# Expert-weight streaming: each item load split into two half-slot DMAs with their own landing semaphores

A Trainium2 kernel in raw Bass, reviewed for correctness before it was run.

## The reference

~~~python
import jax, jax.numpy as jnp
from jax import lax
import numpy as np
D_MODEL = 1024
BATCH = 1
SEQ = 128
DEPTH = 2
DEC_BATCH = 1
DEC_SEQ = 128
PAST_LEN = 128
GRID_W = 64
N_BRANCH = 4
BR_W = D_MODEL // N_BRANCH
MLA_HEADS = 4
MLA_NOPE = 64
MLA_ROPE = 32
MLA_QK = MLA_NOPE + MLA_ROPE
MLA_V = BR_W // MLA_HEADS
MLA_Q_LORA = 256
MLA_KV_LORA = 128
SC_W = BR_W
SC_K = 3
NA_HEADS = 4
NA_HD = BR_W // NA_HEADS
NA_W = NA_HEADS * NA_HD
NA_WIN_R = 8
NA_WIN_C = 16
CF_W = BR_W
CF_K = 31
D_FF = 3584
N_EXPERTS = 8
TOP_K = 2
D_FF_E = 3584
N_DENSE = (DEPTH + 1) // 2
N_MOE = DEPTH // 2
ROPE_THETA = 10000.0
EPS = 1e-6
Q_BLOCK = 128
DENSE_SWEEP_KEYS = 2048
_S1 = MLA_Q_LORA
_S2 = _S1 + MLA_KV_LORA + MLA_ROPE
_S3 = _S2 + 3 * SC_W
_S4 = _S3 + 3 * NA_W
_S5 = _S4 + 2 * CF_W
IN_COLS = _S5 + N_BRANCH * D_MODEL
IN_SPLITS = (_S1, _S2, _S3, _S4, _S5)
kernel_name = 'hybrid_diffusion_mla_natten_conv_step'
def rmsnorm(x, g):
    xf = x.astype(jnp.float32)
    y = xf * lax.rsqrt(jnp.mean(xf * xf, axis=-1, keepdims=True) + EPS)
    return (y * g.astype(jnp.float32)).astype(x.dtype)
def layernorm(x, g, b):
    xf = x.astype(jnp.float32)
    mu = jnp.mean(xf, axis=-1, keepdims=True)
    var = jnp.mean(jnp.square(xf - mu), axis=-1, keepdims=True)
    y = (xf - mu) * lax.rsqrt(var + EPS)
    return (y * g.astype(jnp.float32) + b.astype(jnp.float32)).astype(x.dtype)
def dwconv(x, w):
    K = w.shape[0]
    return lax.conv_general_dilated(x, w[:, None, :].astype(x.dtype), window_strides=(1,),
                                    padding=[(K // 2, K // 2)], dimension_numbers=('NWC', 'WIO', 'NWC'),
                                    feature_group_count=x.shape[-1])
def axial_rope(x):
    S = x.shape[1]
    half = MLA_ROPE // 2
    nf = half // 2
    t = jnp.arange(S)
    inv = ROPE_THETA ** (-jnp.arange(nf, dtype=jnp.float32) / nf)
    def rot(xa, pos):
        ang = pos.astype(jnp.float32)[:, None] * inv[None, :]
        cos = jnp.cos(ang)[None, :, None, :].astype(x.dtype)
        sin = jnp.sin(ang)[None, :, None, :].astype(x.dtype)
        x1, x2 = xa[..., :nf], xa[..., nf:]
        return jnp.concatenate([x1 * cos - x2 * sin, x1 * sin + x2 * cos], axis=-1)
    return jnp.concatenate([rot(x[..., :half], t // GRID_W), rot(x[..., half:], t % GRID_W)], axis=-1)
def rope_tail(x):
    return jnp.concatenate([x[..., :MLA_NOPE], axial_rope(x[..., MLA_NOPE:])], axis=-1)
def _attn(q, k, v, scale):
    s = jnp.einsum('bqhd,bkhd->bhqk', q, k, preferred_element_type=jnp.float32) * scale
    p = jax.nn.softmax(s, axis=-1).astype(v.dtype)
    return jnp.einsum('bhqk,bkhd->bqhd', p, v)
def dense_attention(q, k, v, scale):
    Bn, Sq, H, dq = q.shape
    if k.shape[1] < DENSE_SWEEP_KEYS or Sq % Q_BLOCK:
        return _attn(q, k, v, scale)
    qb = jnp.moveaxis(q.reshape(Bn, Sq // Q_BLOCK, Q_BLOCK, H, dq), 1, 0)
    ob = lax.map(lambda qi: _attn(qi, k, v, scale), qb)
    return jnp.moveaxis(ob, 0, 1).reshape(Bn, Sq, H, v.shape[-1])
def mla_keys_values(ckv, kpe, w_ukv, g_k):
    Bn, L, _ = ckv.shape
    kv = (ckv @ w_ukv).reshape(Bn, L, MLA_HEADS, MLA_NOPE + MLA_V)
    k_pe = jnp.broadcast_to(kpe[:, :, None, :], (Bn, L, MLA_HEADS, MLA_ROPE))
    k = rmsnorm(jnp.concatenate([kv[..., :MLA_NOPE], k_pe], axis=-1), g_k)
    return k, kv[..., MLA_NOPE:]
def neighbourhood_attention(q, k, v, k_ctx, v_ctx, rpb):
    Bn, S, H, dh = q.shape
    R = S // GRID_W
    wr = min(NA_WIN_R, R)
    scale = dh ** -0.5
    qg = q.reshape(Bn, R, GRID_W, H, dh)
    kg = k.reshape(Bn, R, GRID_W, H, dh)
    vg = v.reshape(Bn, R, GRID_W, H, dh)
    rows = jnp.arange(R)
    row_idx = jnp.clip(rows - wr // 2, 0, R - wr)[:, None] + jnp.arange(wr)[None, :]
    k_rows = kg[:, row_idx]
    v_rows = vg[:, row_idx]
    cols = jnp.arange(GRID_W)
    col_start = jnp.clip(cols - NA_WIN_C // 2, 0, GRID_W - NA_WIN_C)
    col_ok = (cols[None, :] >= col_start[:, None]) & (cols[None, :] < col_start[:, None] + NA_WIN_C)
    dr = row_idx - rows[:, None]
    dc = jnp.clip(cols[None, :] - cols[:, None], -(NA_WIN_C - 1), NA_WIN_C - 1)
    bias = rpb[:, dr[:, None, :, None] + (NA_WIN_R - 1), dc[None, :, None, :] + (NA_WIN_C - 1)]
    s_loc = jnp.einsum('brchd,brikhd->bhrcik', qg, k_rows, preferred_element_type=jnp.float32) * scale
    s_loc = jnp.where(col_ok[:, None, :], s_loc + bias[None].astype(jnp.float32), -jnp.inf)
    s_ctx = jnp.einsum('brchd,blhd->bhrcl', qg, k_ctx, preferred_element_type=jnp.float32) * scale
    n_loc = wr * GRID_W
    s = jnp.concatenate([s_loc.reshape(Bn, H, R, GRID_W, n_loc), s_ctx], axis=-1)
    p = jax.nn.softmax(s, axis=-1).astype(v.dtype)
    p_loc = p[..., :n_loc].reshape(Bn, H, R, GRID_W, wr, GRID_W)
    o = (jnp.einsum('bhrcik,brikhd->brchd', p_loc, v_rows)
         + jnp.einsum('bhrcl,blhd->brchd', p[..., n_loc:], v_ctx))
    return o.reshape(Bn, S, H * dh)
def swiglu(h, w_g, w_u, w_d):
    return (jax.nn.silu(h @ w_g) * (h @ w_u)) @ w_d
def moe_swiglu(h, w_router, w_g, w_u, w_d):
    shp = h.shape
    t = h.reshape(-1, D_MODEL)
    logits = (t @ w_router).astype(jnp.float32)
    top_v, top_i = lax.top_k(logits, TOP_K)
    top_w = jax.nn.softmax(top_v, axis=-1)
    gate = jnp.sum(jax.nn.one_hot(top_i, N_EXPERTS, dtype=jnp.float32) * top_w[..., None], axis=1).astype(h.dtype)
    out = jnp.zeros_like(t)
    for e in range(N_EXPERTS):
        out = out + gate[:, e:e + 1] * swiglu(t, w_g[e], w_u[e], w_d[e])
    return out.reshape(shp)
def trunk_layer(x, cvec, l, P, ctx):
    latent = ctx is not None
    Bn, S, _ = x.shape
    mod = (jax.nn.silu(cvec) @ P['w_ada'][l] + P['b_ada'][l]).reshape(cvec.shape[0], 1, 6, D_MODEL)
    shift1, scale1, gate1, shift2, scale2, gate2 = (mod[:, :, i] for i in range(6))
    h = rmsnorm(x, P['g_norm1'][l]) * (1 + scale1) + shift1
    p_qa, p_kva, p_sc, p_na, p_cf, p_gate = jnp.split(h @ P['w_in'][l], IN_SPLITS, axis=-1)
    q = rmsnorm(p_qa, P['g_qa'][l]) @ P['w_uq'][l]
    q = rmsnorm(q.reshape(Bn, S, MLA_HEADS, MLA_QK), P['g_mla_q'][l])
    ckv = rmsnorm(p_kva[..., :MLA_KV_LORA], P['g_kva'][l])
    kpe = p_kva[..., MLA_KV_LORA:]
    k, v = mla_keys_values(ckv, kpe, P['w_ukv'][l], P['g_mla_k'][l])
    if latent:
        q = rope_tail(q)
        k = rope_tail(k)
        k_c, v_c = mla_keys_values(ctx[0], ctx[1], P['w_ukv'][l], P['g_mla_k'][l])
        k = jnp.concatenate([k_c, k], axis=1)
        v = jnp.concatenate([v_c, v], axis=1)
    o_a = dense_attention(q, k, v, MLA_QK ** -0.5).reshape(Bn, S, MLA_HEADS * MLA_V)
    b_g, c_g, xv = jnp.split(p_sc, 3, axis=-1)
    o_b = b_g * dwconv(c_g * xv, P['sc_w'][l])
    q_na, k_na, v_na = (z.reshape(Bn, S, NA_HEADS, NA_HD) for z in jnp.split(p_na, 3, axis=-1))
    q_na = rmsnorm(q_na, P['g_na_q'][l])
    k_na = rmsnorm(k_na, P['g_na_k'][l])
    if latent:
        o_c = neighbourhood_attention(q_na, k_na, v_na, ctx[2], ctx[3], P['na_rpb'][l])
    else:
        o_c = dense_attention(q_na, k_na, v_na, NA_HD ** -0.5).reshape(Bn, S, NA_W)
    a_cf, b_cf = jnp.split(p_cf, 2, axis=-1)
    u = dwconv(a_cf * jax.nn.sigmoid(b_cf), P['cf_w'][l]) + P['cf_b'][l]
    o_d = jax.nn.silu(layernorm(u, P['cf_ln_g'][l], P['cf_ln_b'][l]))
    branches = jnp.stack([o_a, o_b, o_c, o_d], axis=2)
    proj = jnp.einsum('bsnc,ncd->bsnd', branches, P['w_br'][l])
    gates = jax.nn.sigmoid(p_gate.reshape(Bn, S, N_BRANCH, D_MODEL))
    x = x + gate1 * (jnp.sum(gates * proj, axis=2) @ P['w_o'][l])
    h2 = rmsnorm(x, P['g_norm2'][l]) * (1 + scale2) + shift2
    if l % 2 == 0:
        j = l // 2
        f = swiglu(h2, P['w_ff_gate'][j], P['w_ff_up'][j], P['w_ff_down'][j])
    else:
        j = l // 2
        f = moe_swiglu(h2, P['w_router'][j], P['w_e_gate'][j], P['w_e_up'][j], P['w_e_down'][j])
    x = x + gate2 * f
    if latent:
        return x, None
    return x, (ckv, kpe, k_na, v_na)
def setup_inputs(seed: int = 0) -> dict:
    key = jax.random.key(seed)
    ks = iter(jax.random.split(key, 48))
    def nrm(shape, scale=1.0):
        return jax.random.normal(next(ks), shape, jnp.float32) * scale
    def gain(shape):
        return 1.0 + nrm(shape, 0.02)
    D = D_MODEL
    return {
        'x_prompt': nrm((BATCH, SEQ, D)),
        'x_sample': nrm((DEC_BATCH, DEC_SEQ, D)),
        'cache_mla_ckv': nrm((DEC_BATCH, DEPTH, PAST_LEN, MLA_KV_LORA)),
        'cache_mla_kpe': nrm((DEC_BATCH, DEPTH, PAST_LEN, MLA_ROPE)),
        'cache_na_k': nrm((DEC_BATCH, DEPTH, PAST_LEN, NA_HEADS, NA_HD)),
        'cache_na_v': nrm((DEC_BATCH, DEPTH, PAST_LEN, NA_HEADS, NA_HD)),
        'c': nrm((DEC_BATCH, D)),
        'c_ctx': nrm((D,)),
        'w_ada': nrm((DEPTH, D, 6 * D), D ** -0.5),
        'b_ada': nrm((DEPTH, 6 * D), 0.01),
        'g_norm1': gain((DEPTH, D)),
        'w_in': nrm((DEPTH, D, IN_COLS), D ** -0.5),
        'g_qa': gain((DEPTH, MLA_Q_LORA)),
        'w_uq': nrm((DEPTH, MLA_Q_LORA, MLA_HEADS * MLA_QK), MLA_Q_LORA ** -0.5),
        'g_kva': gain((DEPTH, MLA_KV_LORA)),
        'w_ukv': nrm((DEPTH, MLA_KV_LORA, MLA_HEADS * (MLA_NOPE + MLA_V)), MLA_KV_LORA ** -0.5),
        'g_mla_q': gain((DEPTH, MLA_QK)),
        'g_mla_k': gain((DEPTH, MLA_QK)),
        'sc_w': nrm((DEPTH, SC_K, SC_W), SC_K ** -0.5),
        'g_na_q': gain((DEPTH, NA_HD)),
        'g_na_k': gain((DEPTH, NA_HD)),
        'na_rpb': nrm((DEPTH, NA_HEADS, 2 * NA_WIN_R - 1, 2 * NA_WIN_C - 1), 0.1),
        'cf_w': nrm((DEPTH, CF_K, CF_W), CF_K ** -0.5),
        'cf_b': nrm((DEPTH, CF_W), 0.01),
        'cf_ln_g': gain((DEPTH, CF_W)),
        'cf_ln_b': nrm((DEPTH, CF_W), 0.01),
        'w_br': nrm((DEPTH, N_BRANCH, BR_W, D), BR_W ** -0.5),
        'w_o': nrm((DEPTH, D, D), D ** -0.5),
        'g_norm2': gain((DEPTH, D)),
        'w_ff_gate': nrm((N_DENSE, D, D_FF), D ** -0.5),
        'w_ff_up': nrm((N_DENSE, D, D_FF), D ** -0.5),
        'w_ff_down': nrm((N_DENSE, D_FF, D), D_FF ** -0.5),
        'w_router': nrm((N_MOE, D, N_EXPERTS), D ** -0.5),
        'w_e_gate': nrm((N_MOE, N_EXPERTS, D, D_FF_E), D ** -0.5),
        'w_e_up': nrm((N_MOE, N_EXPERTS, D, D_FF_E), D ** -0.5),
        'w_e_down': nrm((N_MOE, N_EXPERTS, D_FF_E, D), D_FF_E ** -0.5),
    }
def reference(x_prompt, x_sample, cache_mla_ckv, cache_mla_kpe, cache_na_k, cache_na_v, c, c_ctx,
              w_ada, b_ada, g_norm1, w_in, g_qa, w_uq, g_kva, w_ukv, g_mla_q, g_mla_k, sc_w,
              g_na_q, g_na_k, na_rpb, cf_w, cf_b, cf_ln_g, cf_ln_b, w_br, w_o, g_norm2,
              w_ff_gate, w_ff_up, w_ff_down, w_router, w_e_gate, w_e_up, w_e_down):
    P = dict(w_ada=w_ada, b_ada=b_ada, g_norm1=g_norm1, w_in=w_in, g_qa=g_qa, w_uq=w_uq, g_kva=g_kva,
             w_ukv=w_ukv, g_mla_q=g_mla_q, g_mla_k=g_mla_k, sc_w=sc_w, g_na_q=g_na_q, g_na_k=g_na_k,
             na_rpb=na_rpb, cf_w=cf_w, cf_b=cf_b, cf_ln_g=cf_ln_g, cf_ln_b=cf_ln_b, w_br=w_br, w_o=w_o,
             g_norm2=g_norm2, w_ff_gate=w_ff_gate, w_ff_up=w_ff_up, w_ff_down=w_ff_down,
             w_router=w_router, w_e_gate=w_e_gate, w_e_up=w_e_up, w_e_down=w_e_down)
    y_prompt = x_prompt
    cvec_ctx = c_ctx[None, :]
    ckv_l, kpe_l, nak_l, nav_l = [], [], [], []
    for l in range(DEPTH):
        y_prompt, st = trunk_layer(y_prompt, cvec_ctx, l, P, None)
        ckv_l.append(st[0])
        kpe_l.append(st[1])
        nak_l.append(st[2])
        nav_l.append(st[3])
    new_mla_ckv = jnp.stack(ckv_l, axis=1)
    new_mla_kpe = jnp.stack(kpe_l, axis=1)
    new_na_k = jnp.stack(nak_l, axis=1)
    new_na_v = jnp.stack(nav_l, axis=1)
    y_sample = x_sample
    for l in range(DEPTH):
        y_sample, _ = trunk_layer(y_sample, c, l, P,
                                  (cache_mla_ckv[:, l], cache_mla_kpe[:, l], cache_na_k[:, l], cache_na_v[:, l]))
    return (y_prompt, y_sample, new_mla_ckv, new_mla_kpe, new_na_k, new_na_v)
_drawn_inputs = setup_inputs
def setup_inputs(seed=0):
    import zlib
    import numpy as np
    out = dict(_drawn_inputs(seed))
    spreads = {}
    factors = {'g_qa': 8.0,
     'g_kva': 2.867,
     'g_mla_q': 4.3,
     'g_mla_k': 8.0,
     'g_na_q': 8.0,
     'g_na_k': 2.995,
     'na_rpb': 4.227,
     'cf_b': 5.4,
     'cf_ln_g': 2.781,
     'cf_ln_b': 5.595}
    for name, (base, spread) in spreads.items():
        noise = np.random.default_rng([zlib.crc32(name.encode()), seed]).standard_normal(out[name].shape)
        drawn = base * np.exp(spread * noise) if base else spread * noise
        out[name] = __import__('jax').numpy.asarray(drawn.astype(out[name].dtype))
    for name, factor in factors.items():
        out[name] = (out[name] * factor).astype(out[name].dtype)
    return out
~~~

## The kernel before

This version passed the check below.

Parts that the change does not touch are left out, as marked.

~~~python
import concourse.bass as bass
from concourse import mybir
from contextlib import ExitStack
F32 = mybir.dt.float32
F32R = mybir.dt.float32r
I32 = mybir.dt.int32
ALU = mybir.AluOpType
ACT = mybir.ActivationFunctionType
AX = mybir.AxisListType
P = 128
D = 1024
KT = D // P
TOK = 128
NT = 2 * TOK
DEPTH = 2
GRID_W = 64
HEADS = 4
QL, KVL, ROPE, NOPE = 256, 128, 32, 64
QK = NOPE + ROPE
HD = 64
BW = 256
CFK, SCK = 31, 3
DFF = 3584
CHUNKS = DFF // 512
NEXP = 8
CAP = 128
OVER = 512 // (CAP + 1)
ITEMS = NEXP + OVER
EPS = 1e-6
RAW = 3
HALF = 2048
PIECE = HALF // 2
PIECES = 4
C_QA, C_SC, C_NA, C_CF, C_GATE = 0, 416, 1184, 1952, 2464
V_N1, V_N2, V_QA, V_CFB, V_LNG, V_LNB, V_SC, V_CF = 0, 8, 16, 18, 20, 22, 24, 30
V_ROWS = V_CF + 2 * CFK
K_ID, K_UP, K_IOTA, K_MASK, K_FLIP = 0, 128, 256, 384, 512
K_COS, K_SIN, K_FOLD, K_BEFORE, K_EXP, K_LEFT = 640, 656, 672, 674, 738, 746
K_COLS = 754
M_TOK, M_SC, M_CF, M_GATE, M_BR, M_O, M_HALVES = 0, 5, 8, 10, 26, 30, 34
def ffn_order():
    order = []
    for c in range(CHUNKS):
        order += [("gate", c), ("up", c)]
        if c:
            order.append(("down", c - 1))
    order.append(("down", CHUNKS - 1))
    return order
FFN = ffn_order()
FFN_HALVES = 2 * len(FFN)
FFN_PIECES = 2 * FFN_HALVES
I_SCATTER = {2: [(0, 5), (1, 6)], 4: [(2, 7), (3, 5)]}
I_TURN = 6
I_SELECT = 20
I_GATHER = 2 * FFN.index(("up", CHUNKS - 1)) + 1
MIXER = [("tok", 0, 2), ("na_qk", 0, 2), ("na_v", 0, 1), ("sc", 0, 2), ("sc", 1, 1), ("cf", 0, 2)] \
    + [("gates", c, 2) for c in range(8)] + [("branch", c, 2) for c in range(2)] + [("out", c, 2) for c in range(2)]
ADA_FIRST = 4
ADA_MIX = {21: (4,), 23: (5,), 25: (6,), 29: (7, 8), 31: (9, 10), 33: (11,)}
def plan_slots():
    slots = [("ada", 0, c, 2) for c in range(ADA_FIRST)]
    for l in range(DEPTH):
# ... lines 63 to 68 left out
        if l == 0:
            ada = 0
            for kind, c in FFN:
                slots.append((kind, 0, c, 2))
                if (kind == "up" and c) or (kind == "down" and c < CHUNKS - 1):
# ... lines 74 to 76 left out
SLOTS = plan_slots()
SLOT_OF = []
FIRST_HALF = []
ROLE = []
MIX, FF, ADA = [[], []], [], [[], []]
for _s, (_kind, _l, _i, _n) in enumerate(SLOTS):
    FIRST_HALF.append(len(SLOT_OF))
    for _h in range(_n):
        _phase, _halves = ("ada", ADA[_l]) if _kind == "ada" else \
            ("ff", FF) if _kind in ("gate", "up", "down") else ("mix", MIX[_l])
        ROLE.append((_phase, _l, len(_halves)))
        _halves.append(len(SLOT_OF))
        SLOT_OF.append((_s, _h))
HALVES = len(SLOT_OF)
X_STAT, X_ROOT, V_TURN = 5, 7, [3, 6]
# ... lines 92 to 94 left out
def tasks_at(H, c_):
    def late(done):
        return done >= 0 and ROLE[done][0] != "ada" and ROLE[done + 1][0] == "ada" and ROLE[done] != ("mix", 0, M_O + 3)
    done = H - 2 + c_
    return [done] if done >= 0 and late(done) != bool(c_) else []
def norm_before(H):
    phase, l, n = ROLE[H]
    return None if n or phase == "ada" else 2 * l + (phase == "ff")
def build(nc, x_prompt, x_sample, cache_mla_ckv, cache_mla_kpe, cache_na_k, cache_na_v, c, c_ctx,
          w_ada, b_ada, g_norm1, w_in, g_qa, w_uq, g_kva, w_ukv, g_mla_q, g_mla_k, sc_w,
          g_na_q, g_na_k, na_rpb, cf_w, cf_b, cf_ln_g, cf_ln_b, w_br, w_o, g_norm2,
          w_ff_gate, w_ff_up, w_ff_down, w_router, w_e_gate, w_e_up, w_e_down, shape_consts,
          y_prompt, y_sample, new_ckv, new_kpe, new_na_k, new_na_v):
    with ExitStack() as ctx:
        def sb(name, shape, dt=F32):
            return ctx.enter_context(nc.sbuf_tensor(name, shape, dt))
        def sem(name):
            return ctx.enter_context(nc.semaphore(name))
        raw = sb("raw", [P, RAW, 2 * HALF])
        whi = sb("whi", [P, PIECES, PIECE], F32R)
        wlo = sb("wlo", [P, PIECES, PIECE], F32R)
# ... lines 116 to 124 left out
        KV = sb("KV", [P, 3, 512])
        QT = sb("QT", [P, 2, HEADS, TOK])
# ... lines 127 to 149 left out
        ps = ctx.enter_context(nc.psum_tensor("ps", [P, 8, 512], F32))
# ... lines 151 to 162 left out
        y_tok = big[:, 2048:3072]
        sel = big[:, 3072:3328].rearrange("p (t s) -> p t s", t=2)
        selg = big[:, 3328:3584].rearrange("p (t s) -> p t s", t=2)
        selT = big[:, 3584:3840]
        arow = qk[0:4, 0:1024].rearrange("p (a n) -> p a n", a=2)
        Q = qk[:, 0:768].rearrange("p (g h d) -> p g h d", g=2, h=HEADS)
        Kn = qk[:, 768:1920].rearrange("p (s h d) -> p s h d", s=3, h=HEADS)
        heads_sq = qk[:, 768:1536]
        Pr = qk[:, 0:1536].rearrange("p (s h d) -> p s h d", s=3, h=HEADS)
        QTf = QT[:, :, :, :].rearrange("p g h t -> p (g h t)")
        KTf = KTt[:, :, :, :].rearrange("p s h t -> p (s h t)")
        qaT = QTf[:, 0:512].rearrange("p (a t) -> p a t", a=2)
        ckvT = KTf[:, 0:384]
        sbias = KV[:, 0, :]
        O = tokA[:, :, 0:256]
        ckc = qk[:, 1536:1664]
        kpc = small[:, 128:160]
        nakc = KV[:, 1, 0:256]
        navc = KV[:, 1, 256:512]
        ropet = big[:, 1024:1536].rearrange("p (a n) -> p a n", a=8)
        hank = KV[:, 2, :].rearrange("p (h k) -> p h k", h=HEADS)
        na_sq = big[:, 0:1024].rearrange("p (g d) -> p g d", g=2)
        ln_sq = QTf[:, 0:512]
        ln_sd = QTf[:, 512:768]
        wr = qk[:, 0:64].rearrange("p (k e) -> p k e", k=KT)
        lg = qk[:, 64:80].rearrange("p (g e) -> p g e", g=2)
        lg2 = qk[:, 80:96].rearrange("p (g e) -> p g e", g=2)
        oh1 = qk[:, 96:112].rearrange("p (g e) -> p g e", g=2)
        oh2 = qk[:, 112:128].rearrange("p (g e) -> p g e", g=2)
        tmp = qk[:, 128:144].rearrange("p (g e) -> p g e", g=2)
        tq = qk[:, 144:160]
        ov = qk[:, 168:176]
        rank = qk[:, 176:184]
        mask = qk[:, 1010:1026].rearrange("p (g e) -> p g e", g=2)
        ohk = qk[:, 184:184 + 8 * OVER].rearrange("p (k e) -> p k e", k=OVER)
        w64 = qk[:, 300:364].rearrange("p (a e) -> p a e", a=8)
        tab = qk[:, 400:400 + 6 * (ITEMS + 1)].rearrange("p (q t i) -> p q t i", q=3, t=2)
        wide = qk[:, 600:600 + 16 * OVER].rearrange("p (t k e) -> p t k e", t=2, k=OVER)
        eidx = qk[:, 900:900 + OVER + 2]
        stage = qk[:, 1000:1006].rearrange("p (q t) -> p q t", q=3)
        raw_landed = [sem(f"raw_landed{i}") for i in range(RAW)]
        (hi_piece, lo_piece, piece_used, consts_in, x_in, cond_in, vrow_in, small_in,
         nacache_in, cache_in, router_in, setup, pool_pow, dve_link, cond_turned, cond_th, cond_ready, cond_hi,
         cond_lo, v_turned, v_kept, x_turned, x_kept, ada_kept, ada_folded, mod_kept,
         sq_done, stat_done, ms_done, sd_done, hF_done, h_hi, h_lo, drained, xv_read,
         proj_read, pair_sum, merged_f, merged_hi, merged_lo, wo_read) = map(sem, (
             "hi_piece lo_piece piece_used consts_in x_in cond_in vrow_in small_in "
             "nacache_in cache_in router_in setup pool_pow dve_link cond_turned cond_th cond_ready cond_hi "
             "cond_lo v_turned v_kept x_turned x_kept ada_kept ada_folded mod_kept "
             "sq_done stat_done ms_done sd_done hF_done h_hi h_lo drained xv_read "
             "proj_read pair_sum merged_f merged_hi merged_lo wo_read").split())
        (stats_in, squared, qa_normed, na_ready, hank_in, bias_turned, bias_kept, latent_turned, latent_kept,
         qkv_done, qkv_kept, qk_ready, heads_turned, heads_kept, scores_done, max_done, exp_done,
         probs_turned, probs_kept, o_done, o_scaled, o_turned, o_hi, o_lo, b_ready, b_hi, b_lo, cf_used,
         conv_v, conv_ready, ln_sum, ln_sq_done, ln_sqsum, ln_ms, ln_sdone, ln_z, ln_th, ln_o, d_hi, d_lo,
         stored) = map(sem, (
             "stats_in squared qa_normed na_ready hank_in bias_turned bias_kept latent_turned latent_kept "
             "qkv_done qkv_kept qk_ready heads_turned heads_kept scores_done max_done exp_done "
             "probs_turned probs_kept o_done o_scaled o_turned o_hi o_lo b_ready b_hi b_lo cf_used "
             "conv_v conv_ready ln_sum ln_sq_done ln_sqsum ln_ms ln_sdone ln_z ln_th ln_o d_hi d_lo "
             "stored").split())
        (ff_act_done, ff_hid_done, ff_hi, ff_lo, ff_read, lg_done, h2_turned, h2_kept,
         mask_done, pos_done, tab_done, staged, sel_done, selT_t, selT_kept, xe_t, xe_hi, xe_lo,
         e_act, e_hid, e_turn, e_hi, e_lo, y_kept, sc_fill, moe_done, fin_t, fin_kept, pair_exp, item_added,
         y_cleared, sum_cleared, y_stored) = map(sem, (
             "ff_act_done ff_hid_done ff_hi ff_lo ff_read lg_done h2_turned h2_kept "
             "mask_done pos_done tab_done staged sel_done selT_t selT_kept xe_t xe_hi xe_lo "
             "e_act e_hid e_turn e_hi e_lo y_kept "
             "sc_fill moe_done fin_t fin_kept pair_exp item_added y_cleared sum_cleared y_stored").split())
        def cols(w, l, a, n):
            return w[l, :, a:a + n].rearrange("(k p) n -> p k n", p=P)
        def slot_parts(kind, l, i):
            if kind == "ada":
                return (8, 512), cols(w_ada, l, 512 * i, 512)
            if kind == "tok":
                return (8, 416), cols(w_in, l, C_QA, 416)
            if kind == "na_qk":
                return (8, 512), cols(w_in, l, C_NA, 512)
            if kind == "na_v":
                return (8, 256), cols(w_in, l, C_NA + 512, 256)
            if kind == "sc":
                return (8, 256 if i else 512), cols(w_in, l, C_SC + 512 * i, 256 if i else 512)
            if kind == "cf":
# ... lines 246 to 250 left out
            if kind == "out":
                return (8, 512), cols(w_o, l, 512 * i, 512)
            if kind == "gate":
                return (8, 512), cols(w_ff_gate, 0, 512 * i, 512)
            if kind == "up":
                return (8, 512), cols(w_ff_up, 0, 512 * i, 512)
            return (4, 1024), w_ff_down[0, 512 * i:512 * i + 512, :].rearrange("(k p) n -> p k n", p=P)
        def piece_views(kind, i, h, c_, raw_slot, buf, item=False):
            width = {"tok": 416, "na_v": 256, "down": 1024}.get(kind, 256 if kind == "sc" and i else 512)
            depth = 4 if kind == "down" else 8
            whole = raw[:, raw_slot, 0:depth * width].rearrange("p (k n) -> p k n", k=depth)
            n = 2 * h + c_
            if kind == "down":
                k, w, part = 1, 1024, whole[:, n:n + 1, :]
            elif kind in ("ada", "tok", "na_qk") or item:
                k, w, part = 2, width, whole[:, 2 * n:2 * n + 2, :]
            else:
                k, w, part = 8, P, whole[:, :, P * n:P * n + P]
            return (part,) + tuple(x[:, buf, 0:k * w].rearrange("p (k n) -> p k n", k=k) for x in (whi, wlo))
        def piece(H, c_):
            s, h = SLOT_OF[H]
            kind, _, i, _ = SLOTS[s]
            return piece_views(kind, i, h, c_, s % RAW, (2 * H + c_) % PIECES)
        def item_piece(hh, c_):
            kind, _ = FFN[hh // 2]
            return piece_views(kind, 0, hh % 2, c_, (len(SLOTS) + hh // 2) % RAW,
                               (2 * (HALVES + hh) + c_) % PIECES, item=True)
        def filled(l, f):
            return 2 * (MIX[l][1 if f < 2 else 3 if f < 4 else f] + 1)
        def ada_banks(l, c_):
            if l:
                return c_ % 2, 2 + c_ % 2
            return 2 * ((7, 4, 5, 6)[c_] if c_ < ADA_FIRST else 4 if c_ % 2 else 7,)
        def vector_bank(m):
            return (1, 2, 5, 6)[m]
        def ff_used(kind, ch):
            return 2 * (FF[2 * FFN.index((kind, ch)) + 1] + 1)
        block = ctx.enter_context(nc.Block())
        @block.sync
        def _(sp):
            sp.dma_start(consts[:, :], shape_consts).then_inc(consts_in, 16)
            sp.dma_start(vrow[0:8, :], c_ctx.rearrange("(k p) -> k p", p=P)).then_inc(cond_in, 16)
            sp.dma_start(vrow[8:16, :], c[0].rearrange("(k p) -> k p", p=P)).then_inc(cond_in, 16)
            for s, (kind, l, i, n) in enumerate(SLOTS):
                (k, w), src = slot_parts(kind, l, i)
                if s >= RAW:
                    sp.wait_ge(lo_piece, 2 * (FIRST_HALF[s - RAW] + SLOTS[s - RAW][3]))
                dst = raw[:, s % RAW, 0:k * w].rearrange("p (k n) -> p k n", k=k)
                sp.dma_start(dst, src).then_inc(raw_landed[s % RAW], 16)
                if s == 0:
                    sp.dma_start(xtok[:, 0, :], x_prompt[0]).then_inc(x_in, 16)
                    sp.dma_start(xtok[:, 1, :], x_sample[0]).then_inc(x_in, 16)
            def item_loads(e, done):
                for j, (kind, ch) in enumerate(FFN):
                    if kind == "down":
                        src = w_e_down[0, bass.ds(e, 1), 512 * ch:512 * ch + 512, :].rearrange(
                            "a (k p) n -> p (a k) n", p=P)
                        k = 4
                    else:
                        w = w_e_gate if kind == "gate" else w_e_up
                        src = w[0, bass.ds(e, 1), :, 512 * ch:512 * ch + 512].rearrange(
                            "a (k p) n -> p (a k) n", p=P)
                        k = 8
                    slot = (len(SLOTS) + j) % RAW
                    sp.wait_ge(lo_piece, done + 2 * (HALVES + 2 * (j - RAW + 1)))
                    sp.dma_start(raw[:, slot, :].rearrange("p (k n) -> p k n", k=k), src)\
                        .then_inc(raw_landed[slot], 16)
            with sp.Fori(0, NEXP) as i:
                item_loads(i, i * FFN_PIECES)
            sp.wait_ge(tab_done, 1)
            n_over = sp.value_load(itab[0:1, 1:2], min_val=0, max_val=OVER)
            with sp.If(n_over > 0):
                with sp.Fori(0, n_over) as j:
                    e = sp.value_load(itab[0:1, bass.ds(j + 2, 1)], min_val=0, max_val=NEXP - 1)
                    item_loads(e, (j + NEXP) * FFN_PIECES)
            sp.wait_ge(fin_kept, 4)
            sp.dma_start(y_prompt[0], xtok[:, 0, :]).then_inc(y_stored, 16)
            sp.dma_start(y_sample[0], xtok[:, 1, :]).then_inc(y_stored, 16)
            sp.wait_ge(y_stored, 32)
            sp.wait_ge(stored, 64 * DEPTH)
        @block.gpsimd
        def _(pool):
            pool.memset(ones[:, :], 1.0).then_inc(setup, 1)
            pool.memset(minus_half[:, :], -0.5).then_inc(setup, 1)
            pool.memset(scpad[:, :, :, :], 0.0).then_inc(setup, 1)
            pool.memset(cfpad[:, :, :, :], 0.0).then_inc(setup, 1)
            def load_vectors(l):
                for src, at, n in ((g_norm1[l], V_N1, 8), (g_norm2[l], V_N2, 8), (g_qa[l], V_QA, 2),
                                   (cf_b[l], V_CFB, 2), (cf_ln_g[l], V_LNG, 2), (cf_ln_b[l], V_LNB, 2)):
                    pool.dma_start(vrow[at:at + n, :], src.rearrange("(k p) -> k p", p=P)).then_inc(vrow_in, 16)
                pool.dma_start(vrow[V_SC:V_SC + 2 * SCK, :], sc_w[l].rearrange("a (k p) -> (a k) p", p=P))\
                    .then_inc(vrow_in, 16)
                pool.dma_start(vrow[V_CF:V_ROWS, :], cf_w[l].rearrange("a (k p) -> (a k) p", p=P))\
                    .then_inc(vrow_in, 16)
            def load_bada(l):
                pool.wait_ge(v_turned, 2 * l + 1)
                pool.dma_start(vrow[0:48, :], b_ada[l].rearrange("(k p) -> k p", p=P)).then_inc(vrow_in, 16)
            pool.wait_ge(cond_turned, 1)
            load_vectors(0)
            load_bada(0)
            for l in range(DEPTH):
                if l:
                    pool.wait_ge(piece_used, 2 * (MIX[l - 1][-1] + 1))
                for dst, src in ((wuq[:, :, :], w_uq[l].rearrange("(k p) n -> p k n", p=P)),
                                 (wukv[:, :], w_ukv[l]),
                                 (gkv_b[:, :], g_kva[l].partition_broadcast(P)),
                                 (gq_b[:, :], g_mla_q[l].partition_broadcast(P)),
                                 (gk_b[:, :], g_mla_k[l].partition_broadcast(P)),
                                 (gnq_b[:, :], g_na_q[l].partition_broadcast(P)),
                                 (gnk_b[:, :], g_na_k[l].partition_broadcast(P))):
                    pool.dma_start(dst, src).then_inc(small_in, 16)
                pool.dma_start(ckc, cache_mla_ckv[0, l]).then_inc(cache_in, 16)
                pool.dma_start(kpc, cache_mla_kpe[0, l]).then_inc(cache_in, 16)
                for rq in range(2):
                    for rk in range(2):
                        src = bass.AP(na_rpb.tensor, l * 1860 + (rk - rq + 7) * 31 + 15 - (GRID_W - 1),
                                      [[1, GRID_W], [465, HEADS], [1, GRID_W]])
                        pool.dma_start(hank[rq * 64:rq * 64 + 64, :, rk * 64:rk * 64 + 64], src)\
                            .then_inc(hank_in, 16)
                if l == 0:
# ... lines 371 to 406 left out
        def _(act):
# ... lines 408 to 411 left out
            def hi(H, c_):
                s, _ = SLOT_OF[H]
                act.wait_ge(raw_landed[s % RAW], 16 * (s // RAW + 1))
                part, h, _ = piece(H, c_)
                if 2 * H + c_ >= PIECES:
# ... lines 417 to 441 left out
            def ada_task(l, n):
                c_, q = divmod(n, 2)
                if q:
                    act.wait_ge(piece_used, 2 * (ADA[l][n] + 1))
# ... lines 446 to 451 left out
            def evac(l, f, dst, func=ACT.Copy, n=512, scale=1.0):
                act.wait_ge(piece_used, filled(l, f))
                act.activation(dst, ps[:, f % 4, 0:n], func, scale=scale).then_inc(drained, 1)
            def squares(dst, src, kept):
                act.wait_ge(drained, kept)
                act.activation(dst, src, ACT.Square).then_inc(squared, 1)
            def keep_heads(u, d, first):
                act.wait_ge(heads_turned, 2 * u + (1 if first else 2))
# ... lines 460 to 468 left out
            def exps(u, scale):
                act.wait_ge(max_done, u + 1)
                for s in range(3):
                    for h in range(HEADS):
                        b = HEADS * s + h
                        src = sbias[:, TOK * h:TOK * h + TOK] if u % 2 and s == 1 else \
                            ps[:, 5 + s, TOK * h:TOK * h + TOK]
                        act.activation(Pr[:, s, h, :], src, ACT.Exp, bias=small[:, 60 + b:61 + b], scale=scale,
                                       accum_out=small[:, 76 + b:77 + b]).then_inc(exp_done, 1)
            def keep_probs(u):
# ... lines 479 to 486 left out
            def mixer_task(l, h):
# ... lines 488 to 521 left out
                if M_GATE <= h < M_BR:
                    n, j = divmod(2 * (h - M_GATE), 8)
                    if h == M_GATE:
                        act.wait_ge(stats_in, 3 * l + 3)
# ... lines 526 to 566 left out
            def ff_task(hh):
                kind, ch = FFN[hh // 2]
                q = hh % 2
                if kind == "gate":
                    act.wait_ge(piece_used, 2 * (FF[hh] + 1))
                    if ch:
                        act.wait_ge(ff_hid_done, 2 * ch - 1 + q)
                    act.activation(ff_act[:, q, :], ps[:, q, :], ACT.Silu).then_inc(ff_act_done, 1)
                if kind == "up":
# ... lines 576 to 579 left out
                    act.activation(flat2(br_hi[:, a:a + 2, :]), ff_hid[:, q, :], ACT.Copy)\
                        .then_inc(ff_hi, 1)
                if hh == FFN_HALVES - 1:
                    for p in range(4):
                        act.wait_ge(ff_read, p + 1)
                        square(p)
            def task(H):
# ... lines 587 to 591 left out
                else:
                    ff_task(n)
            for H in range(HALVES):
                for c_ in range(2):
                    hi(H, c_)
                    for done in tasks_at(H, c_):
                        task(done)
                if H == 1:
                    keep_x()
                if H in (2, 3):
                    act.wait_ge(x_kept, 4)
                    for p in (2 * H - 4, 2 * H - 3):
                        square(p)
                if H == X_ROOT:
                    norm_root(0)
                if H == V_TURN[0] + 2:
                    keep_vectors(0)
                n = norm_before(H)
                if n is not None:
                    if n == 0:
                        keep_vectors(1)
                    else:
                        norm_root(n)
                    norm_hi(n)
                    if n % 2 == 0:
                        act.wait_ge(bias_turned, n // 2 + 1)
                        act.activation(bias[:, :, :].rearrange("p h k -> p (h k)"), ps[:, 6, :], ACT.Copy)\
                            .then_inc(bias_kept, 1)
                    if n == 2:
                        act.wait_ge(stored, 64)
            task(HALVES - 1)
            norm_root(3)
            act.wait_ge(hF_done, 16)
            for n, b in enumerate((0, 2, 1, 3)):
                act.wait_ge(h2_turned, n + 1)
                act.activation(h2tok[:, b // 2, 512 * (b % 2):512 * (b % 2) + 512], ps[:, 4 + b, :], ACT.Copy)\
                    .then_inc(h2_kept, 1)
            act.wait_ge(mask_done, 1)
            act.activation(tq[:, 4:6], tq[:, 4:6], ACT.Exp).then_inc(pair_exp, 1)
            def gathered_hi(n):
                act.wait_ge(xe_t, n)
                act.activation(flat2(hT_hi[:, 0:4, :]), flat2(ps[:, 5:7, :]), ACT.Copy).then_inc(xe_hi, 1)
            gathered_hi(1)
            act.wait_ge(tab_done, 1)
            n_items = act.value_load(itab[0:1, 0:1], min_val=NEXP, max_val=ITEMS)
            def keep_y(i):
                act.wait_ge(piece_used, i * FFN_PIECES + 2 * HALVES)
                act.activation(y_tok, flat2(ps[:, 3:5, :]), ACT.Copy).then_inc(y_kept, 1)
            act.wait_ge(y_cleared, 1)
            with act.Fori(0, n_items) as i:
                def item_hi(hh):
                    slot = len(SLOTS) + hh // 2
                    act.wait_ge(raw_landed[slot % RAW], i * (16 * len(FFN) // RAW) + 16 * (slot // RAW + 1))
                    for c_ in range(2):
                        part, h, _ = item_piece(hh, c_)
                        act.wait_ge(piece_used, i * FFN_PIECES + (2 * (HALVES + hh) + c_ - PIECES + 1))
                        act.activation(h, part, ACT.Copy).then_inc(hi_piece, 1)
                def item_task(hh):
                    kind, ch = FFN[hh // 2]
                    if kind == "gate" and hh % 2:
                        act.wait_ge(piece_used, i * FFN_PIECES + 2 * (HALVES + hh + 1))
                        act.activation(ff_act[:, 0, :], ps[:, 0, :], ACT.Silu).then_inc(e_act, 1)
                    if (kind == "down" and hh % 2 == 0 and ch < CHUNKS - 1) or (kind == "up" and hh % 2 and ch == 0):
                        t = 0 if kind == "up" else ch + 1
                        act.wait_ge(e_turn, i * CHUNKS + (t + 1))
                        a = 2 * (t % 2)
                        if t >= 2:
                            act.wait_ge(piece_used, i * FFN_PIECES + 2 * (HALVES + 2 * FFN.index(("down", t - 2)) + 2))
                        act.activation(flat2(br_hi[:, a:a + 2, :]), ps[:, 2, :], ACT.Copy).then_inc(e_hi, 1)
                for hh in range(FFN_HALVES):
                    item_hi(hh)
                    if hh:
                        item_task(hh - 1)
                    if hh == 1:
                        keep_y(i)
                    if hh == I_TURN + 1:
                        act.wait_ge(selT_t, i + 1)
                        act.activation(selT, ps[:, 6, 0:256], ACT.Copy).then_inc(selT_kept, 1)
                    if hh == I_GATHER + 1:
                        gathered_hi(i + 2)
            keep_y(n_items)
            for b in range(4):
                act.wait_ge(fin_t, b + 1)
                act.activation(xtok[:, b // 2, 512 * (b % 2):512 * (b % 2) + 512], ps[:, b, :], ACT.Copy)\
                    .then_inc(fin_kept, 1)
        @block.vector
        def _(dve):
            links = [0]
            def link(ins):
                links[0] += 1
                ins.then_inc(dve_link, 1)
                dve.wait_ge(dve_link, links[0])
            tt, ts, stt = dve.tensor_tensor, dve.tensor_scalar, dve.scalar_tensor_tensor
            def lo(H, c_):
                part, h, w = piece(H, c_)
                dve.wait_ge(hi_piece, 2 * H + c_ + 1)
                tt(w, part, h.bitcast(F32), ALU.subtract).then_inc(lo_piece, 1)
            dve.wait_ge(cond_th, 1)
            link(ts(small[:, 64:80], small[:, 64:80], 0.5, 0.5, ALU.mult, ALU.add))
# ... lines 691 to 703 left out
            def norm_apply(n):
                l, s = divmod(n, 2)
                dve.wait_ge(mod_kept, 12 * l + (12 if n else ADA_FIRST))
                stt(scaleT[:, s, :, :], modT[:, l, 24 * s + 8:24 * s + 16, :], 1.0,
# ... lines 708 to 771 left out
            def rope(l):
# ... lines 773 to 776 left out
                parts = []
                for n, x in enumerate((Q[:, 1, :, NOPE:QK], Kn[:, 1, :, NOPE:QK])):
                    v = x.rearrange("p h (a b f) -> p h a b f", a=2, b=2)
                    x1, x2 = v[:, :, :, 0, :], v[:, :, :, 1, :]
# ... lines 781 to 807 left out
            def softmax_max(u, scale):
# ... lines 809 to 817 left out
                for s in range(3):
                    src = sbias if u % 2 and s == 1 else ps[:, 5 + s, :]
                    ins = dve.tensor_reduce(small[:, 92 + 4 * s:96 + 4 * s],
                                            src.rearrange("p (h k) -> p h k", h=HEADS), AX.X, ALU.max)
                link(ins)
                link(tt(small[:, 96:100], small[:, 96:100], small[:, 100:104], ALU.max))
# ... lines 824 to 843 left out
            def tap(l, pad, taps, row, k, tile):
                src = pad[:, tile, :, k:k + TOK]
                dst = two(conv[:, tile, :])
                w = vecT[:, l, row + 2 * k + tile:row + 2 * k + tile + 1]
                if k:
                    dve.wait_ge(conv_v, conv_ops[0] - 1)
                    ins = stt(dst, src, w, dst, ALU.mult, ALU.add)
                else:
                    ins = ts(dst, src, w, None, ALU.mult)
                ins.then_inc(conv_v, 1)
                conv_ops[0] += 1
# ... lines 855 to 970 left out
            def ff_task(hh):
                kind, ch = FFN[hh // 2]
                q = hh % 2
                if kind == "up":
# ... lines 975 to 982 left out
                    tt(br_lo[:, a:a + 2, :].rearrange("p a b -> p (a b)"), ff_hid[:, q, :],
                       br_hi[:, a:a + 2, :].bitcast(F32).rearrange("p a b -> p (a b)"), ALU.subtract)\
                        .then_inc(ff_lo, 1)
                if hh == FFN_HALVES - 1:
                    dve.wait_ge(piece_used, ff_used("down", CHUNKS - 1))
                    for j in range(KT):
# ... lines 989 to 995 left out
            def task(H):
# ... lines 997 to 1001 left out
                if H and ROLE[H - 1][0] == "ada" and ROLE[H - 1][2] % 2 and norm_before(H) is None:
                    l, n = ROLE[H - 1][1:]
                    if l or n // 2 >= ADA_FIRST:
                        keep_modulation(l, n // 2)
            for H in range(HALVES):
                for c_ in range(2):
                    lo(H, c_)
                    for done in tasks_at(H, c_):
                        task(done)
                if H == X_STAT + 1:
                    norm_mean(0)
# ... lines 1013 to 1020 left out
                if n is not None:
                    norm_apply(n)
            task(HALVES - 1)
            norm_mean(3)
            norm_apply(3)
# ... lines 1026 to 1055 left out
            def select(n):
                dve.tensor_copy(stage, tab[:, :, :, bass.ds(n, 1)].rearrange("p q t i -> p q (t i)"))\
                    .then_inc(staged, 1)
                dve.wait_ge(staged, n + 1)
# ... lines 1060 to 1102 left out
            with dve.Fori(0, n_items) as i:
                def item_lo(hh):
                    for c_ in range(2):
                        part, h, w = item_piece(hh, c_)
                        dve.wait_ge(hi_piece, i * FFN_PIECES + (2 * (HALVES + hh) + c_ + 1))
                        tt(w, part, h.bitcast(F32), ALU.subtract).then_inc(lo_piece, 1)
                def item_task(hh):
                    kind, ch = FFN[hh // 2]
                    if kind == "up" and hh % 2:
                        dve.wait_ge(e_act, i * CHUNKS + (ch + 1))
                        dve.wait_ge(piece_used, i * FFN_PIECES + 2 * (HALVES + hh + 1))
                        tt(ff_hid[:, 0, :], ff_act[:, 0, :], ps[:, 1, :], ALU.mult).then_inc(e_hid, 1)
                    if (kind == "down" and hh % 2 == 0 and ch < CHUNKS - 1) or (kind == "up" and hh % 2 and ch == 0):
# ... lines 1116 to 1118 left out
                        tt(br_lo[:, a:a + 2, :].rearrange("p a b -> p (a b)"), ps[:, 2, :],
                           br_hi[:, a:a + 2, :].bitcast(F32).rearrange("p a b -> p (a b)"), ALU.subtract)\
                            .then_inc(e_lo, 1)
                for hh in range(FFN_HALVES):
                    item_lo(hh)
                    if hh:
# ... lines 1125 to 1142 left out
        def _(pe):
# ... lines 1144 to 1177 left out
            def ada(l, n, chunk):
                c_, q = divmod(n, 2)
                bank = ada_banks(l, c_)[0]
                if q == 0 and l:
# ... lines 1182 to 1188 left out
                for m in range(2):
                    pe.wait_ge(lo_piece, 2 * ADA[l][n] + m + 1)
                    _, wh, wl = piece(ADA[l][n], m)
                    for k in range(2):
# ... lines 1193 to 1330 left out
            def mixer_half(l, h):
                H = MIX[l][h]
                kind, _, i, _ = SLOTS[SLOT_OF[H][0]]
                q = SLOT_OF[H][1]
                if kind == "na_v" or kind in ("sc", "cf", "gates"):
# ... lines 1336 to 1343 left out
                for c_ in range(2):
                    pe.wait_ge(lo_piece, 2 * H + c_ + 1)
                    _, wh, wl = piece(H, c_)
                    if kind in ("tok", "na_qk"):
# ... lines 1348 to 1378 left out
            def ff(hh):
                kind, ch = FFN[hh // 2]
                q = hh % 2
                if kind == "down":
# ... lines 1383 to 1387 left out
                for c_ in range(2):
                    pe.wait_ge(lo_piece, 2 * FF[hh] + c_ + 1)
                    _, wh, wl = piece(FF[hh], c_)
                    if kind == "down":
# ... lines 1392 to 1405 left out
            to_fold, chunk = None, 0
            for H in range(HALVES):
                phase, l, h = ROLE[H]
                n = norm_before(H)
# ... lines 1410 to 1425 left out
                else:
                    ff(h)
                    chunk = max(chunk, FFN[h // 2][1])
                if to_fold is not None:
                    fold(*to_fold)
# ... lines 1431 to 1491 left out
            with pe.Fori(0, n_items) as i:
                pe.wait_ge(xe_lo, i + 1)
                for hh in range(FFN_HALVES):
                    kind, ch = FFN[hh // 2]
                    q = hh % 2
                    if kind == "down":
# ... lines 1498 to 1500 left out
                    for c_ in range(2):
                        pe.wait_ge(lo_piece, i * FFN_PIECES + (2 * (HALVES + hh) + c_ + 1))
                        _, wh, wl = item_piece(hh, c_)
                        if kind == "down":
# ... lines 1505 to 1541 left out
_INS = ['x_prompt', 'x_sample', 'cache_mla_ckv', 'cache_mla_kpe', 'cache_na_k', 'cache_na_v', 'c', 'c_ctx',
        'w_ada', 'b_ada', 'g_norm1', 'w_in', 'g_qa', 'w_uq', 'g_kva', 'w_ukv', 'g_mla_q', 'g_mla_k', 'sc_w',
        'g_na_q', 'g_na_k', 'na_rpb', 'cf_w', 'cf_b', 'cf_ln_g', 'cf_ln_b', 'w_br', 'w_o', 'g_norm2',
        'w_ff_gate', 'w_ff_up', 'w_ff_down', 'w_router', 'w_e_gate', 'w_e_up', 'w_e_down']
_OUTS = [(1, 128, 1024), (1, 128, 1024), (1, 2, 128, 128), (1, 2, 128, 32), (1, 2, 128, 4, 64), (1, 2, 128, 4, 64)]
def shape_constants():
# ... lines 1548 to 1558 left out
    inv = np.float32(10000.0) ** (-np.arange(8, dtype=np.float32) / np.float32(8))
    for a, pos in enumerate((n // GRID_W, n % GRID_W)):
        ang = pos.astype(np.float32)[:, None] * inv[None, :]
        k[:, K_COS + 8 * a:K_COS + 8 * a + 8] = np.cos(ang)
# ... lines 1563 to 1569 left out
def kernel(**inputs):
# ... lines 1571 to 1576 left out
    for name in _INS + ["shape_consts"]:
        a = shape_constants() if name == "shape_consts" else _np.ascontiguousarray(inputs[name])
        arrays[f"in_{name}_dram"] = a
        args.append(nc.dram_tensor(f"in_{name}_dram", a.shape, _mybir.dt.from_np(a.dtype), kind="ExternalInput").ap())
    for i, shape in enumerate(_OUTS):
        dt = _mybir.dt.from_np(_np.dtype("float32"))
        args.append(nc.dram_tensor(f"out_{i}_dram", shape, dt, kind="ExternalOutput").ap())
    build(nc, *args)
    r = _run(nc, [arrays], core_ids=[0])
    return tuple(r.results[0][f"out_{i}_dram"] for i in range(len(_OUTS)))
~~~

## The change

The change makes the streaming of expert weights finer. Each 2 MiB raw slot used to be loaded by one DMA that waited until the whole previous slot had been split into its high and low parts. Each half is now loaded by its own DMA, gated on the half that used the same space six halves earlier and announced on its own `half_landed` semaphore. The load of a half can start sooner, and ScalarE can start on the first half of a slot before the second has landed.

~~~diff
--- before.py
+++ after.py
@@ -200,8 +200,9 @@
         wide = qk[:, 600:600 + 16 * OVER].rearrange("p (t k e) -> p t k e", t=2, k=OVER)
         eidx = qk[:, 900:900 + OVER + 2]
         stage = qk[:, 1000:1006].rearrange("p (q t) -> p q t", q=3)
         raw_landed = [sem(f"raw_landed{i}") for i in range(RAW)]
+        half_landed = [sem(f"half_landed{i}") for i in range(2 * RAW)]
         (hi_piece, lo_piece, piece_used, consts_in, x_in, cond_in, vrow_in, small_in,
          nacache_in, cache_in, router_in, setup, pool_pow, dve_link, cond_turned, cond_th, cond_ready, cond_hi,
          cond_lo, v_turned, v_kept, x_turned, x_kept, ada_kept, ada_folded, mod_kept,
          sq_done, stat_done, ms_done, sd_done, hF_done, h_hi, h_lo, drained, xv_read,
@@ -300,22 +301,24 @@
                 if s == 0:
                     sp.dma_start(xtok[:, 0, :], x_prompt[0]).then_inc(x_in, 16)
                     sp.dma_start(xtok[:, 1, :], x_sample[0]).then_inc(x_in, 16)
             def item_loads(e, done):
-                for j, (kind, ch) in enumerate(FFN):
+                for hh in range(FFN_HALVES):
+                    j, q = divmod(hh, 2)
+                    kind, ch = FFN[j]
                     if kind == "down":
-                        src = w_e_down[0, bass.ds(e, 1), 512 * ch:512 * ch + 512, :].rearrange(
+                        a = 512 * ch + 256 * q
+                        src = w_e_down[0, bass.ds(e, 1), a:a + 256, :].rearrange("a (k p) n -> p (a k) n", p=P)
+                        k = 2
+                    else:
+                        w = w_e_gate if kind == "gate" else w_e_up
+                        src = w[0, bass.ds(e, 1), 512 * q:512 * q + 512, 512 * ch:512 * ch + 512].rearrange(
                             "a (k p) n -> p (a k) n", p=P)
                         k = 4
-                    else:
-                        w = w_e_gate if kind == "gate" else w_e_up
-                        src = w[0, bass.ds(e, 1), :, 512 * ch:512 * ch + 512].rearrange(
-                            "a (k p) n -> p (a k) n", p=P)
-                        k = 8
                     slot = (len(SLOTS) + j) % RAW
-                    sp.wait_ge(lo_piece, done + 2 * (HALVES + 2 * (j - RAW + 1)))
-                    sp.dma_start(raw[:, slot, :].rearrange("p (k n) -> p k n", k=k), src)\
-                        .then_inc(raw_landed[slot], 16)
+                    sp.wait_ge(lo_piece, done + 2 * (HALVES + hh - 2 * RAW + 1))
+                    sp.dma_start(raw[:, slot, HALF * q:HALF * q + HALF].rearrange("p (k n) -> p k n", k=k), src)\
+                        .then_inc(half_landed[2 * slot + q], 16)
             with sp.Fori(0, NEXP) as i:
                 item_loads(i, i * FFN_PIECES)
             sp.wait_ge(tab_done, 1)
             n_over = sp.value_load(itab[0:1, 1:2], min_val=0, max_val=OVER)
@@ -639,10 +642,10 @@
                 act.activation(y_tok, flat2(ps[:, 3:5, :]), ACT.Copy).then_inc(y_kept, 1)
             act.wait_ge(y_cleared, 1)
             with act.Fori(0, n_items) as i:
                 def item_hi(hh):
-                    slot = len(SLOTS) + hh // 2
-                    act.wait_ge(raw_landed[slot % RAW], i * (16 * len(FFN) // RAW) + 16 * (slot // RAW + 1))
+                    slot = (len(SLOTS) + hh // 2) % RAW
+                    act.wait_ge(half_landed[2 * slot + hh % 2], i * (16 * len(FFN) // RAW) + 16 * (hh // 2 // RAW + 1))
                     for c_ in range(2):
                         part, h, _ = item_piece(hh, c_)
                         act.wait_ge(piece_used, i * FFN_PIECES + (2 * (HALVES + hh) + c_ - PIECES + 1))
                         act.activation(h, part, ACT.Copy).then_inc(hi_piece, 1)
~~~

## The check

The check is the build for the chip, then a run in the instruction-level simulator with its race detector on. The run must end, and the outputs must be finite and agree with the reference within bounds. The ways it can end:

A. it passes
B. a data race: two accesses to the same memory (SBUF, PSUM or DRAM) that nothing orders, a PSUM bank conflict among them
C. a semaphore race: a wait that different increments can meet, or an increment or clear that is not ordered with a wait and can change what the wait sees
D. deadlock or hang: instructions wait on each other for ever, whether the build finds the cycle, the simulator stops, or the run times out
E. NaN or inf turns up in an output or on the way
F. wrong values: finite, but they differ from the reference by more than the check allows
G. a read of memory that was never written or still holds another tile's data, or an access out of bounds
H. the build refuses the kernel: no space, an operand or instruction that the hardware rules do not allow, or a check of the builder such as low-precision accumulation
I. the chip stops the program with an error

## The review, before the run

**Layout of a half.** For gate and up, the slot is `[P, 8, 512]`. Half `q` loads rows `512*q` to `512*q+511`, which are k = 4q..4q+3, into offset `HALF*q` = 2048q = 4q·512. For down, the slot is `[P, 4, 1024]`, and half `q` loads k = 2q, 2q+1, again at 2048q. With `item=True`, `piece_views` reads `whole[:, 2 * n:2 * n + 2, :]` with n = 2h + c_, so rows 4h..4h+3. Down reads `whole[:, n:n + 1, :]`, so rows 2h, 2h+1. Every item half reads only its own half of the slot. Safe.

**Landing counts.** FFN has 21 entries and RAW is 3, so each slot half receives 7 loads per item, or 112 increments. The wait is `i * (16 * len(FFN) // RAW) + 16 * (hh // 2 // RAW + 1)`, which is 112i plus 16 to 112. Since 21 is a multiple of 3, the slot sequence repeats each trip. `half_landed` starts at zero and only item loads raise it, so dropping the SLOTS offset is right. Successive loads on one semaphore are separated by a `lo_piece` wait on the consumer of the earlier load. Safe.

**Reuse inside the item stream.** Half hh replaces half hh-6. That half is finished when `lo_piece` reaches done + 2(HALVES + hh - 5), which is exactly the new wait. Across trips, hh = 0 with done = 84 asks for 2(HALVES + 37), the end of half 36 of the previous item. Safe. The overflow loop continues the same arithmetic through `(j + NEXP) * FFN_PIECES`.

**Reuse at the hand-over from the mixer: the place that deserves the least trust.** In trip 0, hh = 0..5 overwrite slots filled by the last three entries of SLOTS. Layer 1 ends with the MIXER tail, so these are branch 1, out 0 and out 1, two halves each. They are not row-split: `piece_views` takes its last arm, `k, w, part = 8, P, whole[:, :, P * n:P * n + P]`. Each piece is 128 columns across all eight k rows, so both mixer halves read both physical halves of the slot.

For hh = 0 the wait is `lo_piece` >= 2(HALVES - 5). That value is reached when half HALVES-6, the first half of branch 1, is done. Half HALVES-5 still has to read columns 256..511 of k = 0..7. The DMA into `raw[:, slot, 0:2048]` overwrites k = 0..3 of those columns.

The pending readers are ScalarE in `hi` (`act.activation` of the piece) and VectorE in `lo` (`tt(w, part, h.bitcast(F32), ALU.subtract)`). The two `lo` reads of half HALVES-5 come after the very increment that releases the DMA. SP has no other wait that covers them: its last earlier wait, for the final slot, only asks for 2(HALVES - 6).

The same happens for hh = 2 (wait 2(HALVES - 3), while half HALVES-3 of out 0 is unread) and hh = 4 (wait 2(HALVES - 1), while half HALVES-1 of out 1 is unread). The odd halves wait for the whole slot and are sound. The old wait, 2(HALVES + 2(j - 2)), gave 2(HALVES - 4) at j = 0 and covered both halves.

The detector should see a DMA write against unordered ScalarE and VectorE reads of `raw`. If it did not, layer 1's branch or output weights could mix with expert weights and give wrong finite values.

**Other checks.** The visible named semaphores go from 118 to 124, below the 256 on the core, of which some are reserved. The DMA patterns stay three-dimensional with contiguous runs of 2 or 4 KiB. No wait asks for a count that cannot come: the new waits are equal to or lower than the old ones, so no new deadlock. `whi`/`wlo` reuse is untouched and still gated by `piece_used`. Numerics are unchanged.

Chances: A 4%, B 88%, C 1%, D 1%, E 1%, F 4%, G 0.5%, H 0.5%, I 0%.

Forecast: B

## The result

The version failed with a data race.

~~~text
RaceCondition: Single-core race (core 0)
WRITE(raw) without proper synchronization with prior op READ(raw) which is Activation instruction #572, but this WRITE is only synchronized with Activation instructions through #569. The current op is SDMA packets on HWDGE queue of SP (qSPDynamicHW) engines 0,1,2,3,4,5,6,7,8,9,10,11,12,13,14,15 (#86 on engine 0).
Prior Instruction I-2390 : ACT Activation wait:S[piece_used]>=303 out=[dt.float32r@whi_set+2048:[[4096, 128], [1, 1024]]] in=[dt.float32@raw_set+256:[[12288, 128], [512, 8], [1, 128]], 0, 1, 0] func=ActivationFunctionType.Copy  update:S[hi_piece]++1
Current Instruction I-230 :  SP DMACopy out=[dt.float32@raw_set:[[12288, 128], [512, 4], [1, 512]], R64[SP_bcreg0_lo:SP_bcreg0_hi]] in=[dt.float32@in_w_e_gate_dram_set:R[SP_tmp_228][[3584, 128], [458752, 4], [1, 512]], R64[SP_bcreg0_lo:SP_bcreg0_hi]] queue=qSPDynamicHW mode=Copy oob_is_err=True cce_op=AluOpType.bypass single_packet=False ant_dge_precooked=True  update:S[half_landed0]+=16
~~~

## The repair

A later version passed the same check. Against the failing version:

~~~diff
--- before.py
+++ after.py
@@ -309,19 +309,20 @@
                         a = 512 * ch + 256 * q
                         src = w_e_down[0, bass.ds(e, 1), a:a + 256, :].rearrange("a (k p) n -> p (a k) n", p=P)
                         k = 2
                     else:
                         w = w_e_gate if kind == "gate" else w_e_up
                         src = w[0, bass.ds(e, 1), 512 * q:512 * q + 512, 512 * ch:512 * ch + 512].rearrange(
                             "a (k p) n -> p (a k) n", p=P)
                         k = 4
                     slot = (len(SLOTS) + j) % RAW
-                    sp.wait_ge(lo_piece, done + 2 * (HALVES + hh - 2 * RAW + 1))
+                    split = hh + 1 if hh >= 2 * RAW else 2 * j + 2
+                    sp.wait_ge(lo_piece, done + 2 * (HALVES + split - 2 * RAW))
                     sp.dma_start(raw[:, slot, HALF * q:HALF * q + HALF].rearrange("p (k n) -> p k n", k=k), src)\
                         .then_inc(half_landed[2 * slot + q], 16)
             with sp.Fori(0, NEXP) as i:
                 item_loads(i, i * FFN_PIECES)
             sp.wait_ge(tab_done, 1)
             n_over = sp.value_load(itab[0:1, 1:2], min_val=0, max_val=OVER)
             with sp.If(n_over > 0):
                 with sp.Fori(0, n_over) as j:
                     e = sp.value_load(itab[0:1, bass.ds(j + 2, 1)], min_val=0, max_val=NEXP - 1)
~~~

## Why

**The fault.** In `item_loads`, the new wait is `sp.wait_ge(lo_piece, done + 2 * (HALVES + hh - 2 * RAW + 1))`. It assumes that each half reads only its own half of the slot, so that the half six places earlier in the stream is the last reader of the space now being overwritten. That holds between items, where `piece_views` runs with `item=True` and cuts by k rows.

It does not hold for the last three mixer slots. These take the arm `k, w, part = 8, P, whole[:, :, P * n:P * n + P]`. Each of their pieces is 128 columns of all eight k rows, so both logical halves read both physical halves of the slot.

**The numbers.** The constants give 48 ada halves (24 chunks), 68 mixer halves and 42 dense FFN halves, so `HALVES` is 158. Two slots per layer have only one half, so there are 81 slots. 81 mod 3 is 0, so item entry j = 0 goes to raw slot 0.

At hh = 0 in trip 0 the wait is 2(158 − 5) = 306. The count reaches 306 when pieces 0 to 305 have been split, that is, halves 0 to 152. Half 153 has pieces 306 and 307, and nothing in this wait requires them to have been read.

**The message.**
- The write has `raw_set` with no offset, shape `[512, 4], [1, 512]`, source `w_e_gate`, semaphore `half_landed0`. Gate falls on slot 0 only at j = 0, so this is hh = 0. Only trip 0's wait is low enough.
- The read is at `raw_set+256`, shape `[512, 8], [1, 128]`. That is n = 2 (h = 1, c_ = 0) of slot 0, all eight rows.
- Its destination `whi_set+2048` is buffer 2, and 306 mod 4 is 2. Its `wait:S[piece_used]>=303` fits piece 306 if `hi` waits for 2H + c_ − 3 as `item_hi` does; that line of `hi` is left out.
- The write covers k = 0..3 of those columns. It is ordered after Activation #569, and the read is #572.

The same arithmetic leaves VectorE's `lo` reads of half 153 unordered. It also leaves half 155 exposed at hh = 2 (wait 312 − 2 = 310) and half 157 at hh = 4 (wait 314). The tool stopped at the first pair, so these are counted, not reported.

**The repair.** Two lines change: `split = hh + 1 if hh >= 2 * RAW else 2 * j + 2` and the wait that uses it. For hh = 0 to 5 the waits become 308, 308, 312, 312, 316, 316, which are the values of the version before the split. For hh ≥ 6 the expression equals the failing one.

Only hh = 0, 2 and 4 rise, each by two. Since `lo` waits on `hi_piece` before each subtract, a `lo_piece` count covering the whole slot means that both ScalarE's and VectorE's reads have finished. This adds real ordering; it does not just silence the check.

The rule applies in every trip. In later trips the slot holds row-split item weights, so the extra half waited for there is unneeded, though harmless. The half loads, `half_landed` and the ScalarE landing wait are untouched; the fault lay in the wait before the load.

**Not settled.** The run does not show whether any value was actually corrupted before the detector stopped it.

## On a chip

Yes, it could do harm: nothing holds the expert-weight DMA back until ScalarE and VectorE have read the rest of the mixer slot, so layer 1's branch or output weights could be mixed with expert weights and give finite wrong results. The code shows the missing order, and the Trainium skill's "Trainium Architecture — The Big Picture" says that unsynchronised concurrent access to one memory is a real hazard. Whether the DMA would win the race on a given run is not shown.

## The review in hindsight

The forecast was right, and so was the place. The deciding step was to stop treating the stream as uniform at its start: "They are not row-split: `piece_views` takes its last arm", followed by "so both mixer halves read both physical halves of the slot." Setting the hh = 0 wait, 2(HALVES − 5), against the unread half HALVES-5 then gave the very pair the tool reported: the load of the first gate half against ScalarE's read at column 256.

The review also checked that no earlier SP wait covers the gap ("only asks for 2(HALVES - 6)"), and that the old wait gave 2(HALVES − 4). The repair restores that value. It named ScalarE and VectorE readers alike; the message shows the ScalarE one only. It left HALVES symbolic; working out 158 would have given the plain number 306, but the conclusion did not depend on it.

## What to carry to other kernels

When a load is split so that part of a buffer can be refilled earlier, check that every previous reader of that buffer is split along the same axis. Here item pieces were cut by rows while the mixer pieces before them were cut by columns. Work out the reuse wait separately for the first RAW slots, where the buffer still holds another phase's data, and compare it with the last read of every byte the new write covers. A wait that is exact in steady state proves nothing about the hand-over.
